# A change to a kernel

A Trainium2 kernel in raw Bass. Each change is traced through the code before it is run; then its result is given, and at the end why.

## The inputs

From the reference program:

~~~python
D_MODEL = 1024
BATCH = 1
SEQ = 256
DEPTH = 2
GRID_W = 64
HEAD_DIM = 128
ATTN_WIDTH = D_MODEL
N_HEADS = ATTN_WIDTH // HEAD_DIM
N_KV_HEADS = 2
GROUP = N_HEADS // N_KV_HEADS
KV_WIDTH = N_KV_HEADS * HEAD_DIM
Q_BLOCK = 128
ROPE_THETA = 10000.0
ROPE_HALF = HEAD_DIM // 2
POOL_WINDOWS = (2, 4, 8, 16)
N_POOL_GROUPS = 4
POOL_WIDTH = D_MODEL // 2
POOL_GROUP_DIM = POOL_WIDTH // N_POOL_GROUPS
IN_COLS = ATTN_WIDTH + 2 * KV_WIDTH + POOL_WIDTH + 2 * D_MODEL
N_PEER_HEADS = 8
PEER_QUERY_DIM = 512
SUBKEY_DIM = PEER_QUERY_DIM // 2
N_KEYS = 128
N_EXPERTS = N_KEYS * N_KEYS
PEER_TOPK = 16
TOKEN_BLOCK = 128
N_ADA = 6
EPS = 1e-6
CTX_LEN = 256
N_HEADS_2 = 16
HEAD_DIM_2 = D_MODEL // N_HEADS_2
D_FF = 2816
N_MIXERS = 2
NA_KH_MAX = 8
NA_KW = 16
NA_QC = 16
NA_KBW = 2 * NA_KW
CONV_W = 3
ROPE_BASE = 10000.0
N_MOD = 9
N_NA_LAYERS = (DEPTH + N_MIXERS - 1) // N_MIXERS
N_CONV_LAYERS = DEPTH // N_MIXERS
DN_ALPHA = (2.0 * DEPTH) ** 0.25
LN_EPS = 1e-6
def setup_inputs(seed=0):
    out = dict(first_inputs(seed))
    for name, value in second_inputs(seed + 1).items():
        if name != "x":
            out[name + "_2"] = value
    return out
def setup_inputs(seed=0):
    import zlib
    import numpy as np
    out = dict(_drawn_inputs(seed))
    spreads = {}
    factors = {'ada_b': 3.935,
     'norm_mix_w': 3.745,
     'q_norm_w': 8.0,
     'k_norm_w': 8.0,
     'pool_scale': 4.09,
     'norm_ffn_w': 2.795,
     'ctx_2': 200.0,
     'ada_b_2': 4.44,
     'na_rpb_2': 64.0,
     'c_ctx_2': 8.0}
    for name, (base, spread) in spreads.items():
        noise = np.random.default_rng([zlib.crc32(name.encode()), seed]).standard_normal(out[name].shape)
        drawn = base * np.exp(spread * noise) if base else spread * noise
        out[name] = jnp.asarray(drawn.astype(out[name].dtype))
    for name, factor in factors.items():
        out[name] = (out[name] * factor).astype(out[name].dtype)
    return out
~~~

## The kernel

This version passes the check below. Parts that the changes do not touch are left out, as marked.

~~~python
from collections import namedtuple
import numpy as np
import concourse.bass as bass
from concourse import mybir
from concourse.alu_op_type import AluOpType as ALU
F32 = mybir.dt.float32
F32R = mybir.dt.float32r
U32 = mybir.dt.uint32
ACT = mybir.ActivationFunctionType
AX = mybir.AxisListType
P = 128
D = 1024
KT = D // P
T = 256
TT = T // P
DEPTH = 2
# ... lines 17 to 45 left out
MIXED_FOLDS = [("fold2", n // 3) if n % 3 == 2 else ("fold1.1", n - n // 3) for n in range(21)] + \
# ... lines 47 to 49 left out
def folds_after():
    out = {}
    def put(stage, units, name, columns):
        assert len(units) == len(columns), (stage, len(units), len(columns))
        for k, column in zip(units, columns):
            out[stage, k] = (name, column)
# ... lines 56 to 71 left out
    one = list(range(6 * KT))
    beside_layer(0, "fold1.0", one[16:48])
    beside_layer(1, "fold1.1", one[16:48])
    two = list(range(DEPTH * 72))
    put("query.1", (5, 9, 13, 17, 21, 25, 29, 30), "fold2", two[40:48])
    place_of = dict(zip(FOLDED_BESIDE_VALUES[0], MIXED_FOLDS))
    for k, (name, column) in place_of.items():
        put("expert_v.0", (k,), name, [column])
    put("expert_v.1", FOLDED_BESIDE_VALUES[1], "fold2", two[EARLY_COLUMNS:21])
# ... lines 81 to 87 stand in the diff
    put("conv_in", range(5, 17, 2), "fold2", two[130:136])
    put("ffn.1.1", rows_of(range(8)), "fold2", two[136:144])
    return out
def plan():
    rows = []
    sources = {}
    placed = 0
    def add(name, units, split, groups=0, source=None, skip=0):
# ... lines 96 to 99 left out
        if source is None:
# ... lines 101 to 105 left out
    for l in range(DEPTH):
# ... lines 107 to 114 left out
        add(f"expert_v.{l}", KEYS, True)
    add("ffn.0.0", 3 * FF_TILES, True, FF_TILES)
    add("ffn.0.0.x", 3 * FF_TILES, True, FF_TILES, source="ffn.0.0")
    add("kv_ctx", 16, True, 8, source="qkv_matrix", skip=8)
# ... lines 119 to 150 left out
        before = ROW_UNITS if name.startswith("w_in") else 0
# ... lines 152 to 183 left out
    at, out = 0, {}
# ... lines 185 to 191 left out
    at, out = 0, {}
# ... lines 193 to 196 left out
class Steps:
    def __init__(self):
        self.n = 0
    def one(self):
# ... lines 201 to 204 left out
        self.at = {}
    def __call__(self, name, k=1):
        self.at[name] = self.at.get(name, 0) + k
        return self.at[name]
def build(nc, ctx, stream, columns, tables, x_in, ctx_in, rpb, c_rows, norm_rows, head_rows, h_spill, c_spill, gate_spill, out):
    stages, order, place, spans, folded_units, fold_at, _ = plan()
# ... lines 211 to 214 left out
    def sb(name, shape, dt=F32):
        return ctx.enter_context(nc.sbuf_tensor(name, shape, dt))
    def sem(name):
        return ctx.enter_context(nc.semaphore(name))
    X = sb("X", [P, KT, T])
    xhl_at = -(-nc.sbuf_base // 32) * 32
    XHL = sb("XHL", [P, KT, 2, T], F32R)
    XH, XL = XHL[:, :, 0, :], XHL[:, :, 1, :]
# ... lines 223 to 230 left out
    AH = nc.alloc_sbuf_tensor_at("AH", [P, 2, T], F32R, offset=side_at + 4 * 6 * T)
    AL = nc.alloc_sbuf_tensor_at("AL", [P, 2, T], F32R, offset=side_at + 4 * 8 * T)
# ... lines 233 to 246 left out
    mean_d = sb("mean_d", [P, P])
# ... lines 248 to 251 left out
        at = 72 * DEPTH if side else 72 * l
# ... lines 253 to 269 left out
        tt, half = CHUNKS[c]
        return XT[:, tt, HALF * half:HALF * (half + 1)]
    def stat(at, n=1):
        return small[:, at:at + n]
    TOTAL, LOCAL, SPREAD, APART, BETWEEN, MEAN, VARIANCE, DEVIATION, INVERSE, OFFSET = (0, 4, 8, 12, 14, 16, 18, 20, 22, 24)
    bank = ctx.enter_context(nc.psum_tensor("bank", [P, 8, 512], F32))
    banks = [bank[:, i, :] for i in range(8)]
# ... lines 277 to 280 left out
    def A(at, n):
        return arena[:, at:at + n]
    def tiles(at, n, w=T):
        return arena[:, at:at + n * w].rearrange("p (n w) -> p n w", w=w)
# ... lines 285 to 287 left out
        at = col_at[name][0]
# ... lines 289 to 295 left out
    PROJ, SQ, QW, ROT, ROPED, RMS = 0, 8192, 10752, 13312, 15872, 18432
# ... lines 297 to 300 left out
    MODUL, ATTNO, MERGED = 12288, 8192, 14336
# ... lines 302 to 310 left out
    CTX, BIAS, X2, TAB2, RMS2 = 0, 2048, 10240, 14336, 16128
    QT, KTL, KTC, TMP, VNAT = 16384, 18432, 22528, 26624, 28672
    ZSQ = VNAT
# ... lines 314 to 319 left out
    first_pair = (XH, XL, XHL[:, :, :, :].rearrange("p k two t -> p k (two t)"))
    second_pair = (X2HL[:, :, 0, :], X2HL[:, :, 1, :], X2HL[:, :, :, :].rearrange("p k two t -> p k (two t)"))
# ... lines 322 to 331 left out
    def heads_of(at, tt, keys=False):
# ... lines 333 to 352 left out
        at = NORM_ROWS[n] + D * which + HALF * half
# ... lines 354 to 383 left out
    squares_ready = sem("squares_ready")
    stat_ready = sem("stat_ready")
    rms_ready = sem("rms_ready")
    m_ready = sem("m_ready")
# ... lines 388 to 393 stand in the diff
    dve_step = sem("dve_step")
    act_step = sem("act_step")
    space_free = sem("space_free")
    x_done = sem("x_done")
# ... lines 398 to 414 left out
    sum_turned = sem("sum_turned")
# ... lines 416 to 435 left out
    evacuated = sem("evacuated")
# ... lines 437 to 472 left out
    OPENED = 2
    PAIR_BANKS, SWAP_BANKS = (4, 0), (0, 1, 2, 3, 6, 7, 6, 7)
# ... lines 475 to 498 left out
    def _(sp):
        seen = Seen()
# ... lines 501 to 515 left out
        for half in range(2):
            part = slice(KT // 2 * half, KT // 2 * (half + 1))
            sp.dma_start(X[:, part, :], x_in[:, part, :]).then_inc(x_loaded[half], 16)
# ... lines 519 to 546 left out
        for st in stages.values():
# ... lines 548 to 576 left out
        for c, (tt, half) in enumerate(CHUNKS):
# ... lines 578 to 581 left out
    def _(pool):
        pool.memset(mean_d[:, :], 1.0 / D).then_inc(constants_set, 1)
# ... lines 584 to 590 left out
        for l in range(DEPTH):
# ... lines 592 to 619 left out
            for n, after in ((0, 2), (1, 5), (2, 30)) if l else ((2, 1), (0, 4), (1, 7)):
                pool.wait_ge(halves_free, SLOTS + 2 * (stages[f"expert_v.{l}"].s + after))
                if n < 2:
                    view, loaded = (c_experts, c_context)[n], experts_c_loaded
                else:
                    view, loaded = c_kept, context_c_loaded if l else kept_c_loaded
                pool.dma_start(view[:, :, :], c_spill[n if n < 2 or l == 0 else 1, :, :]
                               .rearrange("p (n w) -> p n w", w=D // 2)).then_inc(loaded, 16)
        for n in range(2):
            pool.wait_ge(h_stored[n], 16 * KEYS // 2 * DEPTH)
# ... lines 630 to 634 left out
        pool.wait_ge(gate_done, KEYS * DEPTH)
        pool.dma_start(c_ffn, c_spill[0, :, :].rearrange("p (n w) -> p n w", w=D // 2)).then_inc(ffn_c_loaded, 16)
        pool.wait_ge(space_free, DEPTH)
# ... lines 638 to 640 left out
        pool.dma_start(tiles(CTX, KT), ctx_in).then_inc(ctx_loaded, 16)
# ... lines 642 to 655 left out
        for k in range(KT):
            pool.wait_ge(view_step, k + 1)
            pool.tensor_scalar(X[:, k, :], X[:, k, :], view_coef[:, 1, k:k + 1], None, ALU.add).then_inc(view_ready, 1)
# ... lines 659 to 687 left out
    def _(act):
        seen = Seen()
        steps = Steps()
        raws = {}
        def hi(st, k, i=0, per=0):
# ... lines 693 to 706 left out
        def group_done(st, k, i=0, per=0):
            act.wait_ge(halves_free, SLOTS + 2 * (st.s + k + 1) + 2 * per * i)
        def product(st, evacuate=None, a=0, b=None, then=None, opened=False, both=False):
            b = st.units if b is None else b
            def take(k, i, per):
                if evacuate is not None:
                    group_done(st, k, i, per)
                    bank = banks[OPENED + k] if opened and k < 2 else banks[4 + (st.g + k) % 2]
                    evacuate(k + per * i, bank, 2 + st.g + k + 1 + per * i)
            def step(k, i, per):
                hi(st, k + 1, i, per)
                take(k, i, per)
            if opened:
                hi(st, 2)
                take(0, 0, 0)
                take(1, 0, 0)
                a = 2
            count = b - a - (b == st.units)
            rounds = count // 4 if count >= 8 and st.name not in mixed_stages else 0
            if rounds:
                with act.Fori(0, rounds) as i:
                    for k in range(a, a + 4):
                        step(k, i, 4)
            for k in range(a + 4 * rounds, a + count):
                step(k, 0, 0)
            if b == st.units:
                if then is not None:
                    hi(then, 0)
                if both:
                    hi(then, 1)
                take(b - 1, 0, 0)
        acts = [0]
        def second_part(at):
            def evacuate(k, bank, released):
                act.activation(arena[:, bass.ds(at + k * T, T)], bank[:, T:2 * T], ACT.Copy).then_inc(parts_copied, 1)
            return evacuate
        def to_arena(at, func=ACT.Copy, scale=1.0):
# ... lines 744 to 747 left out
        def pairs(st, nin, func, hooks=None, then=None, opened=False):
# ... lines 749 to 766 left out
            def fn(j, i, body):
                if j >= summed_from:
                    act.wait_ge(gate_summed, seen("gate_summed"))
# ... lines 770 to 803 left out
        def operand(ks, source, shift=None, pair=first_pair):
            for k in ks:
                act.wait_ge(m_ready, seen("m_ready"))
                if shift is None:
                    act.activation(pair[0][:, k, :], source[:, k, :], ACT.Copy).then_inc(xh_ready, 1)
                else:
                    act.activation(pair[0][:, k, :], source[:, k, :], ACT.Identity, bias=shift(k)).then_inc(xh_ready, 1)
        def squares(view, sq, semaphore, name, ks=range(KT)):
            for k in ks:
                if name is not None:
                    act.wait_ge(semaphore, seen(name))
                act.activation(A(sq + k * T, T), view[:, k, :], ACT.Square).then_inc(squares_ready, 1)
        def root(bank, dst):
            act.wait_ge(stat_ready, seen("stat_ready"))
            act.activation(dst, bank, ACT.Sqrt, bias=eps[:, 0:1]).then_inc(rms_ready, 1)
        def take_table(func):
            act.activation(small[:, UNREAD:UNREAD + 1], eps[:, 0:1], func)
        def token_root(bank, func, dst, updates=0):
# ... lines 822 to 825 left out
        def copy_sum(st):
            for half in range(2):
                sum_closed(act, st, half)
                act.activation(token_sums[:, 0, HALF * half:HALF * (half + 1)], banks[half][:, :],
                               ACT.Copy).then_inc(sum_copied[0], 1)
# ... lines 831 to 835 left out
        modul = tiles(MODUL, KT)
        for l in range(DEPTH):
            st = stages[f"w_in.{l}"]
            if l == 0:
                take_table(ACT.Sqrt)
                for half in range(2):
                    act.wait_ge(x_loaded[half], 16)
                    for k in range(KT // 2 * half, KT // 2 * (half + 1)):
                        act.activation(A(SQ + k * T, T), X[:, k, :], ACT.Square).then_inc(squares_ready, 1)
                root(banks[6][:, 0:T], rms)
                for k in range(KT):
                    act.wait_ge(m_ready, seen("m_ready"))
# ... lines 848 to 850 left out
                    act.activation(XH[:, k, :], modul[:, k, :], ACT.Copy).then_inc(xh_ready, 1)
# ... lines 852 to 861 left out
            def square_heads(tt, bank, at, n):
                act.activation(A(SQ + tt * TOKEN_HEADS + at, n), bank[:, 0:n], ACT.Square).then_inc(head_squares, 1)
# ... lines 864 to 959 left out
            def square_tile(k, bank, released):
                act.wait_ge(group_free, released)
                act.activation(arena[:, bass.ds(SQ + k * T, T)].unsqueeze(1), X[:, bass.ds(k, 1), :],
                               ACT.Square).then_inc(squares_ready, 1)
# ... lines 964 to 974 left out
            for c in range(4):
                if c == 3:
                    hi(U, 0)
                for tt in range(TT):
                    if tt == 0:
                        act.wait_ge(route_scores, seen("route_scores"))
# ... lines 981 to 990 left out
            for u in range(KEYS):
# ... lines 992 to 1020 left out
                if u in EXP_AT:
                    hi(U, u + 2)
                    act.wait_ge(top_shifted, seen("top_shifted"))
# ... lines 1024 to 1027 left out
            for j in range(2, KEYS):
# ... lines 1029 to 1031 left out
                if k is not None:
                    if k == 0:
                        act.wait_ge(folded, folds_by("fold2", 20))
                    act.wait_ge(m_ready, seen("m_ready"))
# ... lines 1036 to 1042 left out
        ctx_tiles, modul, rms = tiles(CTX, KT), tiles(TMP, KT), A(RMS2, T)
        def shift_of(l, base, side):
            return lambda k: second_mod(l, base + k, base + k + 1, side)
        shift = lambda k: coef[:, 1, k:k + 1]
        def stream_root(bank, updates):
            if updates:
                act.wait_ge(view_ready, KT * updates)
            root(bank, rms)
# ... lines 1051 to 1065 left out
        def boundary(n):
# ... lines 1067 to 1070 left out
            def round_tile(k):
# ... lines 1072 to 1075 left out
                act.activation(XH[:, k, :], modul[:, k, :], ACT.Copy).then_inc(xh_ready, 1)
            round_tile(0)
            round_tile(1)
            for k in range(2, KT):
                if k in MOVED_BY_SCALAR:
                    act.wait_ge(pair_turned, KT // 2 * n + k // 2 + 1)
                    act.activation(modul[:, k, :], turned_tile(n, k), ACT.Identity, bias=coef[:, 1, k:k + 1],
                                   scale=coef[:, 0, k:k + 1]).then_inc(moved_here, 1)
                round_tile(k)
        hooks = {-1: lambda: copy_sum(stages[f"expert_v.{DEPTH - 1}"]), 0: lambda: squares(X, ZSQ, x_done, "x_done"),
                 4: lambda: stream_root(banks[6][:, 0:T], 0)}
        for n in range(4):
            hooks[6 + n] = lambda n=n: operand((2 * n, 2 * n + 1), modul, shift_of(0, 0, 0), second_pair)
        pairs(stages["ffn.0.0"], 2, ACT.Silu, hooks, then=stages["ffn.0.0.x"], opened=True)
# ... lines 1090 to 1098 stand in the diff
            for tt in tts:
                for half in range(2):
                    act.activation(A(VNAT + (tokens + tt) * D + HALF * half, HALF), banks[2 * tt + half][:, :],
                                   ACT.Copy).then_inc(v_ready, 1)
        st = stages["kv_ctx"]
        keep = to_arena(KTC)
        product(st, keep, 0, 1)
        copy_sum(stages["ffn.0.0.x"])
        product(st, keep, 1, 5)
        seen("stat_ready")
        squares(X, ZSQ, centred, "centred", range(0, 4))
        product(st, keep, 5, 6)
        squares(X, ZSQ, centred, "centred", range(4, KT))
        product(st, keep, 6, 8)
        product(st, None, 8, 9)
        stream_root(banks[7][:, 0:T], 1)
        product(st, None, 9, 11)
        for n in range(4):
            product(st, None, 11 + n, 12 + n)
            operand((2 * n, 2 * n + 1), modul, shift, second_pair)
        product(st, None, 15, 16, then=stages["qkv"])
        values(st, 2)
        st = stages["qkv"]
        product(st, to_arena(QT), 0, 16)
        product(st, None, 16, 24, then=stages["na_o"])
        take_table(ACT.Exp)
        before = DEPTH * HEADS
# ... lines 1126 to 1167 left out
        st = stages["conv_o"]
# ... lines 1169 to 1181 left out
    def _(dve):
        seen = Seen()
        steps = Steps()
        tt_op = dve.tensor_tensor
        MUL, ADD, SUB = ALU.mult, ALU.add, ALU.subtract
        def step(ins):
            ins.then_inc(dve_step, steps.one())
        def settle():
            dve.wait_ge(dve_step, steps.n)
        def lo(st, k, i=0, per=0):
# ... lines 1192 to 1226 left out
        def lo_whole(st, k):
            n, q = 2 * (st.s + k), place[st.name, k]
            dve.wait_ge(hi_ready, n + 2)
            high, low = (view[:, n % 4:n % 4 + 2, :].rearrange("p n w -> p (n w)") for view in (wh, wl))
            tt_op(low, raw[:, q % 4, :], high.bitcast(F32), SUB).then_inc(lo_ready, 2)
        def group_done(st, k, i=0, per=0):
            dve.wait_ge(halves_free, SLOTS + 2 * (st.s + k + 1) + 2 * per * i)
        def product(st, evacuate=None, a=0, b=None, then=None, opened=False):
            b = st.units if b is None else b
            def take(k, i, per):
                if evacuate is not None:
                    group_done(st, k, i, per)
                    bank = banks[OPENED + k] if opened and k < 2 else banks[4 + (st.g + k) % 2]
                    evacuate(k + per * i, bank)
            def one(k, i, per):
                lo(st, k + 1, i, per)
                take(k, i, per)
            if opened:
                lo(st, 2)
                take(0, 0, 0)
                take(1, 0, 0)
                a = 2
            count = b - a - (b == st.units)
            rounds = count // 4 if count >= 8 and st.name not in mixed_stages else 0
            if rounds:
                with dve.Fori(0, rounds) as i:
                    for k in range(a, a + 4):
                        one(k, i, 4)
            for k in range(a + 4 * rounds, a + count):
                one(k, 0, 0)
            if b == st.units:
                if then is not None:
                    lo(then, 0)
                take(b - 1, 0, 0)
        def summed(at):
            def evacuate(k, bank):
                dve.wait_ge(parts_copied, seen("parts_copied"))
                part = arena[:, bass.ds(at + k * T, T)]
                tt_op(part, bank[:, 0:T], part, ADD).then_inc(group_free, 1)
            return evacuate
        def residual(factors):
            def evacuate(k, bank):
                dve.scalar_tensor_tensor(X[:, bass.ds(k, 1), :], bank[:, 0:T].unsqueeze(1), factors(k),
                                         X[:, bass.ds(k, 1), :], MUL, ADD).then_inc(group_free, 1)
            return evacuate
        def pairs(st, nin, combine, hooks=None, then=None, opened=False, before_acc=None):
# ... lines 1273 to 1281 left out
            def sums(j):
# ... lines 1283 to 1285 left out
                dve.wait_ge(parts_copied, seen("parts_copied"))
                tt_op(AG[:, j % 2, :], gate[:, 0:T], AG[:, j % 2, :], ADD).then_inc(gate_summed, 1)
                dve.wait_ge(parts_copied, seen("parts_copied"))
                tt_op(AP_[:, j % 2, :], up[:, 0:T], AP_[:, j % 2, :], ADD).then_inc(group_free, 1)
            def middle(j, i, body):
# ... lines 1291 to 1301 left out
                if j >= summed_from:
                    dve.wait_ge(combined, seen("combined"))
# ... lines 1304 to 1341 left out
        def rest(ks, source, shift=None, pair=first_pair):
            for k in ks:
                dve.wait_ge(xh_ready, seen("xh_ready"))
# ... lines 1345 to 1350 left out
        def scaled(ks, src, dst, factor, over=None):
# ... lines 1352 to 1357 left out
        def operand(src, dst, factor, shift, over=None, pair=first_pair):
            scaled((0, 1), src, dst, factor, over)
            for k in range(KT):
                rest((k,), dst, shift, pair)
                if k + 2 < KT:
                    scaled((k + 2,), src, dst, factor, over)
        def invert(rms):
            dve.wait_ge(rms_ready, seen("rms_ready"))
# ... lines 1366 to 1373 left out
        def add_bias(l, which, a, b, sides=1):
# ... lines 1375 to 1378 left out
            else:
                for side in range(sides):
                    view = second_mod(l, a, b, side)
                    step(tt_op(view, view, column(f"ada_b_2.{l}", a, b - a), ADD))
            settle()
        def copy_sum(st):
            for half in range(2):
                sum_closed(dve, st, half)
                dve.tensor_copy(token_sums[:, 1, HALF * half:HALF * (half + 1)], banks[2 + half][:, :])\
                   .then_inc(sum_copied[1], 1)
        def stream_sum(st, factor, view, semaphore):
            copy_sum(st)
            add_turned(factor, view, semaphore)
        def add_turned(factor, view, semaphore):
            for k in range(KT):
                if k % 2 == 0:
                    dve.wait_ge(sum_turned, seen("sum_turned"))
                dve.scalar_tensor_tensor(view[:, k, :], turned_sum(k), factor(k), view[:, k, :], MUL,
                                         ADD).then_inc(semaphore, 1)
        def rest_of_head(k):
            dve.wait_ge(xh_ready, seen("xh_ready"))
# ... lines 1400 to 1416 left out
        X_ = X[:, :, :]
        for l in range(DEPTH):
            shift1, scale1, gate1 = (lambda k, a=a: mod1[:, l, a + k:a + k + 1] for a in (0, 8, 16))
            shift2, _, _ = (lambda k, a=a: mod1[:, l, a + k:a + k + 1] for a in (24, 32, 40))
            modul = tiles(MODUL, KT)
# ... lines 1422 to 1478 left out
            def square_sums(tt, half, keys=False):
                if keys:
                    dve.wait_ge(head_squares, 6 * l + 4 + tt + 1)
                    dve.reduce_sum(A(SQUARE_SUMS + TT * HEADS + KV_HEADS * tt, KV_HEADS),
                                   heads_of(SQ, tt, True).rearrange("p (h w) -> p h w", w=P), AX.X).then_inc(head_sums, 1)
                else:
                    dve.wait_ge(head_squares, 6 * l + 2 * tt + half + 1)
                    dve.reduce_sum(A(SQUARE_SUMS + HEADS * tt + 4 * half, 4),
                                   heads_of(SQ, tt)[:, HALF * half:HALF * (half + 1)].rearrange("p (h w) -> p h w", w=P),
                                   AX.X).then_inc(head_sums, 1)
            def invert_heads(at, width):
                dve.wait_ge(head_rms, seen("head_rms"))
# ... lines 1491 to 1504 left out
            def rotate(tt, keys=False):
                settle()
                tt_op(heads_of(ROT, tt, keys), heads_of(SQ, tt, keys), heads_of(QW, tt, keys), ADD).then_inc(rotated, 1)
# ... lines 1508 to 1618 left out
            def gate_pool(b):
                view = A(PROJ + 24 * T + 512 * b, 512)
                tt_op(view, view, banks[b][:, :], MUL).then_inc(pool_gated, 1)
# ... lines 1622 to 1639 left out
            for h in range(HEADS):
# ... lines 1641 to 1644 left out
                dve.wait_ge(xh_ready, seen("xh_ready"))
# ... lines 1646 to 1649 left out
            def gate_attention(k, bank):
                tt_op(A(ATTNO + k * T, T), bank[:, 0:T], A(PROJ + (16 + k) * T, T), MUL).then_inc(group_free, 1)
# ... lines 1652 to 1654 left out
                tt_op(modul[:, k, :], A(ATTNO + k * T, T), A(PROJ + (24 + k) * T, T), ADD).then_inc(m_ready, 1)
# ... lines 1656 to 1787 left out
            for tt in range(TT):
                dve.wait_ge(top_exp, seen("top_exp"))
# ... lines 1790 to 1800 left out
            for tt in range(TT):
                tokens = slice(tt * P, (tt + 1) * P)
                dve.wait_ge(choices_turned, seen("choices_turned"))
# ... lines 1804 to 1807 left out
            high, low = weight_parts
# ... lines 1809 to 1819 left out
            def close_gates(b):
                dve.wait_ge(lows_copied, first + b + 1)
                part = batch(A(b * HOT, HOT))
                tt_op(part, gate_halves(b)[:, :, 0, :], part, ADD).then_inc(gate_banks_free, 1)
# ... lines 1824 to 1864 left out
            for j in range(2, KEYS):
# ... lines 1866 to 1872 left out
                if (V.name, j) in fold_after:
                    name, n = fold_after[V.name, j]
                    if name == "fold2":
# ... lines 1876 to 1887 left out
                if k is not None:
                    dve.wait_ge(ctx_staged[k % 2], 16 * (k // 2 + 1))
                    staged = HS[:, k % 2, :]
                    dve.tensor_scalar(staged, staged, coef[:, 0, k:k + 1], coef[:, 1, k:k + 1], MUL, ADD)\
                       .then_inc(m_ready, 1)
                k = ctx_tile_at(j, 2) if l else None
                if k is not None:
                    dve.wait_ge(xh_ready, seen("xh_ready"))
# ... lines 1896 to 1898 left out
            if l == 0:
                stream_sum(V, lambda k: mod1[:, 0, 40 + k:41 + k], X_, x_done)
        ctx_tiles, modul, rms = tiles(CTX, KT), tiles(TMP, KT), A(RMS2, T)
        factor, shift = (lambda k: coef[:, 0, k:k + 1]), (lambda k: coef[:, 1, k:k + 1])
        def stream_coefficients(weight, bias=None):
            step(dve.tensor_scalar(view_coef[:, 0, :], column(weight, 0, KT), ALPHA, None, MUL))
            if bias is not None:
# ... lines 1906 to 1908 left out
        def residual_factor(l, base, side, res):
            step(dve.tensor_scalar(scale[:, :], modulation(l, base, 2, side), res, None, MUL))
            settle()
        def gate_factor(l, base, res, n):
# ... lines 1913 to 1927 stand in the diff
            dve.tensor_scalar(part, part, ALPHA, None, MUL).then_inc(ctx_scaled, 1)
        def ffn_combine(j, i, body, bank):
            return tt_op(AP_[:, j % 2, :], AG[:, j % 2, :], bank[:, T:2 * T], MUL)
        lo(stages["ffn.0.0"], 1)
        seen("stat_ready", 2 * DEPTH + 1)
        def last_experts():
            add_turned(lambda k: mod1[:, DEPTH - 1, 40 + k:41 + k], X_, x_done)
        def pieces(at, src, over, shift, pair):
            out = {}
            for n in range(5):
                def piece(n=n):
                    if n:
                        rest((2 * n - 2, 2 * n - 1), modul, shift, pair)
                    if n < 4:
                        scaled((2 * n, 2 * n + 1), src, modul, factor, over)
                out[at + n] = piece
            return out
        def first_coefficients():
# ... lines 1946 to 1952 stand in the diff
        def context_gate():
            add_bias(0, 2, 16, 24, sides=2)
            residual_factor(0, 0, 1, 0.5)
        hooks[15] = context_gate
        hooks[16], hooks[17] = lambda: scale_context(0), lambda: scale_context(1)
        pairs(stages["ffn.0.0"], 2, ffn_combine, hooks, then=stages["ffn.0.0.x"], opened=True, before_acc=last_experts)
        def context_sum():
            dve.wait_ge(ctx_scaled, 2)
            add_turned(factor_of_sum, ctx_tiles, evacuated)
        factor_of_sum = lambda k: scale[:, k:k + 1]
        def context_inverse():
            invert(rms)
            add_bias(0, 2, 24, 40, sides=2)
            operand_coefficients(0, 24, 1, "ln_g.0.0", "ln_b.0.0")
        def context_normed(half):
# ... lines 1968 to 1982 stand in the diff
        st = stages["kv_ctx"]
        product(st, None, 0, 1)
        dve.wait_ge(view_ready, KT)
# ... lines 1986 to 1996 stand in the diff
        invert(rms)
        product(st, None, 9, 11)
        for n, piece in pieces(11, X_, rms, shift, second_pair).items():
            piece()
            product(st, None, n, n + 1, then=stages["qkv"])
        st = stages["qkv"]
        product(st, None, 0, 10)
        def rope2(at, cos, sin, c, n):
            x = tiles(at + 512 * c, 2)
            step(tt_op(tiles(TMP, 2), x, spread(cos, 2), MUL))
            settle()
            dve.wait_ge(swapped, seen("swapped"))
# ... lines 2009 to 2011 left out
            tt_op(x, x, tiles(TMP, 2), ADD).then_inc(roped, 1)
            dve.wait_ge(roped, 5 * DEPTH + n + 1)
# ... lines 2014 to 2021 left out
        before = DEPTH * HEADS
        def maxes2(n):
            t, qb = divmod(n, 2)
            o = 8 * (n % 4)
            for i in range(2):
                bank = banks[PAIR_BANKS[n % 2] + i]
                dve.wait_ge(scores_ready, before + 2 * n + i + 1)
                step(tt_op(bank[:, 0:T], bank[:, 0:T], A(BIAS + (qb * HEADS2 + 2 * t + i) * T, T), ADD))
            for i in range(2):
                dve.wait_ge(dve_step, steps.n - 1)
                step(dve.reduce_max(small[:, o + i:o + i + 1], banks[PAIR_BANKS[n % 2] + i][:, :], AX.X))
# ... lines 2033 to 2117 left out
        def variance(n):
            dve.wait_ge(spread_ready, len(CHUNKS) * (n + 1))
            settle()
            tt_op(stat(VARIANCE, TT), stat(BETWEEN, TT), stat(SPREAD + TT, TT), ADD).then_inc(variance_ready, 1)
# ... lines 2122 to 2125 left out
        def boundary(st, n, then):
# ... lines 2127 to 2132 left out
            for tt, a, b in ((0, 0, T), (1, 0, T), (1, T, D)):
                part = XT[:, tt, a:b]
                dve.tensor_scalar(part, part, stat(MEAN + tt), stat(INVERSE + tt), ADD, MUL).then_inc(normed_second, 1)
            def moved(k):
                dve.wait_ge(pair_turned, KT // 2 * n + k // 2 + 1)
                dve.tensor_scalar(modul[:, k, :], turned_tile(n, k), coef[:, 0, k:k + 1], coef[:, 1, k:k + 1], MUL,
                                  ADD).then_inc(moved_ready, 1)
# ... lines 2140 to 2166 left out
        def shift_base(n, c):
            dve.wait_ge(base_step, len(CHUNKS) * (n - 1) + c + 1)
            _, half = CHUNKS[c]
            tt_op(tokens_of(c), tokens_of(c), norm_row(n - 1, 1, half), ADD).then_inc(base_ready, 1)
        def ffn(name, l, which, n, after=None):
# ... lines 2172 to 2190 left out
        st = stages["conv_in"]
        cu, conv = tiles(CU, KT, T + 2), tiles(CT, KT)
        b_gate, c_gate, hv = tiles(CONV, KT), tiles(CONV + 8 * T, KT), tiles(CONV + 16 * T, KT)
        product(st, None, 0, 4, opened=True)
# ... lines 2195 to 2206 left out
        def convolve(k):
# ... lines 2208 to 2216 left out
            tt_op(modul[:, k, :], conv[:, k, :], b_gate[:, k, :], MUL).then_inc(m_ready, 1)
# ... lines 2218 to 2244 left out
        def finished(c, weighted_at):
            dve.wait_ge(dve_step, weighted_at)
            tt, half = CHUNKS[c]
            dve.scalar_tensor_tensor(tokens_of(c), A(GATED + HALF * c, HALF), stat(INVERSE + tt), norm_row(4, 1, half), MUL,
                                     ADD).then_inc(out_ready, 1)
# ... lines 2250 to 2261 left out
    def _(pe):
        seen = Seen()
# ... lines 2264 to 2320 left out
        def product(st, a=0, b=None, pair=first_pair, opened=False, merged=False):
            b = st.units if b is None else b
            def one(k, i, per):
                if not (opened and k < 4 and per == 0):
                    pe.wait_ge(group_free, st.g + k + 1 + per * i)
                if merged and k:
                    merged_tile(st, k, i, per, banks[4 + (st.g + k) % 2][:, :], pair)
                elif merged:
                    pe.wait_ge(xl_ready, made[st.name])
                    merged_tile(st, k, i, per, banks[4 + (st.g + k) % 2][:, :], pair)
                else:
                    tile(st, k, i, per, banks[4 + (st.g + k) % 2][:, 0:T], pair)
            if opened:
                pe.wait_ge(group_free, st.g + 2)
                if merged:
                    merged_opening(st, [banks[OPENED + c][:, :] for c in range(2)], pair)
                else:
                    opening(st, [banks[OPENED + c][:, 0:T] for c in range(2)], pair, False)
                one(2, 0, 0)
                one(3, 0, 0)
                a = 4
            elif a == 0:
                one(0, 0, 0)
                a = 1
            rounds = (b - a) // 4 if b - a >= 8 else 0
            if rounds:
                with pe.Fori(0, rounds) as i:
                    for k in range(a, a + 4):
                        one(k, i, 4)
            for k in range(a + 4 * rounds, b):
                one(k, 0, 0)
# ... lines 2352 to 2360 left out
        def token_rows(st, k, i, per, j, first, final, by_tokens=False):
            for half in range(2):
                n = 2 * (st.s + k) + half
                pe.wait_ge(lo_ready, n + 1 + 2 * per * i)
                for tt in range(TT):
                    out = banks[2 * tt + half][:, :]
                    high, low = AH[:, j, tt * P:(tt + 1) * P], AL[:, j, tt * P:(tt + 1) * P]
                    pe.matmul(out, high, wh[:, n % 4, :], start=first, stop=False)
                    pe.matmul(out, high, wl[:, n % 4, :], start=False, stop=False)
                    last = pe.matmul(out, low, wh[:, n % 4, :], start=False, stop=final)
# ... lines 2371 to 2395 left out
        def value_rows(st, a, b, pair):
            for k in range(a, b):
                kt = k - (st.units - KT)
                for half in range(2):
                    n = 2 * (st.s + k) + half
                    pe.wait_ge(lo_ready, n + 1)
                    for tt in range(TT):
                        out, at = banks[2 * tt + half][:, :], slice(tt * P, (tt + 1) * P)
                        high, low = pair[0][:, kt, at], pair[1][:, kt, at]
                        pe.matmul(out, high, wh[:, n % 4, :], start=kt == 0, stop=False)
# ... lines 2406 to 2412 stand in the diff
            hooks = hooks or {}
            summed_from = SUMMED_FROM.get(st.name, count)
            def first(j, i, body):
                g = st.g + j + 1
                pe.wait_ge(group_free, g + 1 + body * i)
                for c in range(nin):
                    k = nin + j * per + c if j >= 0 else c
# ... lines 2420 to 2423 left out
            def last(j, i, body, start=False, final=False):
                pe.wait_ge(act_ready, acts[0] + j + 1 + body * i)
                token_rows(st, min(nin + j * per + nin, count * per - 1), i, body * per, j % 2, start, final,
                           st.name in BOUNDARIES)
            if opened:
# ... lines 2429 to 2433 left out
            else:
                first(-1, 0, 0)
            if -1 in hooks:
                hooks[-1]()
# ... lines 2438 to 2445 stand in the diff
            loops = (count - 1 - peeled) // body
            with pe.Fori(0, loops) as i:
                for b in range(peeled, peeled + body):
                    first(b, i, body)
# ... lines 2450 to 2455 left out
        def turn_sum():
            for half in range(2):
                n = seen("sum_copied")
# ... lines 2459 to 2464 left out
                    if o % 2:
                        last.then_inc(sum_turned, 1)
        def column_mean(view, bank, semaphore, name):
            for k in range(KT):
# ... lines 2469 to 2474 stand in the diff
        def mean_square(sq, bank):
            column_mean(tiles(sq, KT), bank, squares_ready, "squares_ready")
        def plain_rows():
            for k in range(KT):
# ... lines 2479 to 2488 left out
        for l in range(DEPTH):
            mean_square(SQ, banks[6])
# ... lines 2491 to 2584 left out
            def add_square(k):
                pe.wait_ge(squares_ready, seen("squares_ready"))
# ... lines 2587 to 2592 left out
            add_square(KT - 1).then_inc(stat_ready, 1)
# ... lines 2594 to 2610 left out
            U, V = stages[f"expert_u.{l}"], stages[f"expert_v.{l}"]
# ... lines 2612 to 2622 left out
            for u in range(KEYS):
                pe.wait_ge(group_free, U.g + u + 1)
                tile(U, u, 0, 0, banks[4 + (U.g + u) % 2][:, 0:T], first_pair)
                if u == 0:
                    pe.wait_ge(route_evacuated, 8 * (l + 1))
                if u == TURN_AT:
                    for tt in range(TT):
                        pe.wait_ge(choices_ready, seen("choices_ready"))
# ... lines 2631 to 2639 left out
                token_rows(V, j, i, 2, j % 2, start, final)
            row(0, start=True)
            with pe.Fori(0, KEYS // 2 - 1) as i:
                for j in (1, 2):
                    row(j, i)
# ... lines 2645 to 2668 stand in the diff
                pe.wait_ge(tables_loaded, 16 * (DEPTH + 1))
            if n >= 6:
                pe.wait_ge(turned_used, n - 1)
            pe.matmul(banks[SWAP_BANKS[n]][:, :], swap2, A(at + 512 * c, 512), start=True, stop=True).then_inc(swapped, 1)
        st = stages["qkv"]
        product(st, 0, 10, second_pair)
# ... lines 2675 to 2678 left out
        product(st, 10, 16, second_pair)
        pe.wait_ge(turned_used, 4)
        value_rows(st, 16, 18, second_pair)
        pe.wait_ge(rms_ready, 2 * DEPTH + 3)
# ... lines 2683 to 2686 left out
        value_rows(st, 18, 21, second_pair)
        swap(KTL, 2, 6)
        swap(KTL, 3, 7)
        value_rows(st, 21, 23, second_pair)
        before = DEPTH * HEADS
# ... lines 2692 to 2725 left out
        pe.wait_ge(roped, 5 * DEPTH + 5)
        scores2(0)
        value_rows(stages["qkv"], 23, 24, second_pair)
        pe.wait_ge(roped, 5 * DEPTH + 8)
# ... lines 2730 to 2740 left out
        def projection_rows(st, a, b):
            for k in range(a, b):
                pe.wait_ge(xl_ready, made[st.name] - KT + k + 1)
                for half in range(2):
                    n = 2 * (st.s + k) + half
                    pe.wait_ge(lo_ready, n + 1)
                    for tt in range(TT):
                        out, at = banks[2 * tt + half][:, :], slice(tt * P, (tt + 1) * P)
                        high, low = XH[:, k, at], XL[:, k, at]
# ... lines 2750 to 2793 left out
    at, n = table_places()
    out = np.zeros((P, n), np.float32)
    def put(name, value):
        a, w = at[name]
        out[:, a:a + w] = value
# ... lines 2799 to 2805 left out
        half = d // (2 * quarter)
# ... lines 2807 to 2842 left out
    stages, _, _, _, _, fold_at, placed = plan()
    stream = np.empty((placed, P, UNIT), np.float32)
    def put(name, units):
        at = stages[name].source
        stream[at:at + len(units)] = units
# ... lines 2848 to 2876 left out
    at = stages["qkv"].source + 2 * KT
# ... lines 2878 to 2883 left out
    at, n = column_places()
    out = np.empty((P, n), np.float32)
    def put(name, v):
        a, w = at[name]
        out[:, a:a + w] = np.asarray(v).reshape(w, P).T
# ... lines 2889 to 2935 left out
~~~

## The check

Each version is built for the chip and then run in the instruction-level simulator with its race detector on. The run must end, and the outputs must be finite and agree with the reference within bounds. A version can fail by a data race, a semaphore race, a deadlock, NaN or inf, wrong values, a read of memory that it has not written, or a refusal by the build. The simulator fills memory that was never written with NaN and refuses most reads of bytes that still belong to an earlier tile.

## Change 1, to the kernel above

~~~diff
--- before.py
+++ after.py
@@ -81,7 +81,7 @@
     put("ffn.0.0", rows_of((2, 3, 4) + tuple(range(10, 21))), "fold2", two[21:35])
     put("ffn.0.0.x", rows_of(range(21)), "fold2", two[35:40] + two[48:64])
     put("ffn.0.0.x", [3 + 3 * j for j in (1, 2, 3, 4, 7)], "fold2", two[64:69])
-    put("kv_ctx", (5, 6, 7, 10), "fold2", two[69:73])
+    put("kv_ctx", (5, 6, 8, 10), "fold2", two[69:73])
     put("qkv", (0, 1, 2, 3, 5, 7, 9, 11, 15, 17, 19, 21), "fold2", two[73:85])
     put("ffn.0.1", sorted(rows_of(range(21)) + [3 + 3 * j for j in (2, 4, 6)]), "fold2", two[85:109])
     put("ffn.1.0", rows_of(range(21)), "fold2", two[109:130])
@@ -388,6 +388,7 @@
     xh_ready = sem("xh_ready")
     xl_ready = sem("xl_ready")
     centred = sem("centred")
+    tiles_summed = sem("tiles_summed")
     act_fn = sem("act_fn")
     ah_ready = sem("ah_ready")
     act_ready = sem("act_ready")
@@ -1090,9 +1091,9 @@
         def context_squares():
             seen("stat_ready")
             squares(ctx_tiles, ZSQ, centred, "centred")
-        hooks = {-1: lambda: copy_sum(stages["ffn.0.0"]), 1: context_squares, 4: lambda: stream_root(banks[7][:, 0:T], 1)}
+        hooks = {-1: lambda: copy_sum(stages["ffn.0.0"]), 2: context_squares, 5: lambda: stream_root(banks[7][:, 0:T], 1)}
         for n in range(4):
-            hooks[8 + n] = lambda n=n: operand((2 * n, 2 * n + 1), modul, shift)
+            hooks[9 + n] = lambda n=n: operand((2 * n, 2 * n + 1), modul, shift)
         pairs(stages["ffn.0.0.x"], 2, ACT.Silu, hooks, then=stages["kv_ctx"])
         def values(st, tokens, tts=range(TT)):
             group_done(st, st.units - 1)
@@ -1913,15 +1914,26 @@
             if n:
                 dve.wait_ge(gate_ready, n)
             dve.tensor_scalar(scale[:, :], modulation(l, base, 2, 0), res, None, MUL).then_inc(gate_column, 1)
-        def centre(view, tile_wise=True):
-            dve.wait_ge(stat_ready, seen("stat_ready"))
-            for k in range(KT):
+        def centre(view, ks=range(KT)):
+            if ks[0] == 0:
+                dve.wait_ge(stat_ready, seen("stat_ready"))
+                seen("stat_ready")
+            for k in ks:
                 tt_op(view[:, k, :], view[:, k, :], banks[6][:, 0:T], SUB).then_inc(centred, 1)
-            seen("stat_ready")
         def update_view(ks, updated=view_step):
             for k in ks:
                 dve.scalar_tensor_tensor(X[:, k, :], X[:, k, :], view_coef[:, 0, k:k + 1], rms, MUL, MUL)\
                    .then_inc(updated, 1)
+        def sum_tiles(view):
+            low, half, one = tiles(ZSQ, KT // 2), tiles(ZSQ, KT // 4), tiles(ZSQ, 1)
+            step(tt_op(low, view[:, 0:KT // 2, :], view[:, KT // 2:KT, :], ADD))
+            settle()
+            step(tt_op(half, half, low[:, KT // 4:KT // 2, :], ADD))
+            settle()
+            tt_op(one, one, half[:, 1:2, :], ADD).then_inc(tiles_summed, 1)
+        def sum_squares(n):
+            dve.wait_ge(squares_ready, KT * (2 * DEPTH + n))
+            sum_tiles(tiles(ZSQ, KT))
         def scale_context(n):
             dve.wait_ge(ctx_loaded, 16)
             part = A(CTX + KT * T // 2 * n, KT * T // 2)
@@ -1946,7 +1958,7 @@
             operand_coefficients(0, 0, 0, "final_norm")
             stream_coefficients("final_norm")
             invert(rms)
-        hooks = {-1: lambda: copy_sum(stages[f"expert_v.{DEPTH - 1}"]), 5: first_coefficients}
+        hooks = {-1: lambda: copy_sum(stages[f"expert_v.{DEPTH - 1}"]), 2: lambda: sum_squares(1), 5: first_coefficients}
         hooks.update(pieces(6, X_, rms, lambda k: second_mod(0, k, k + 1), second_pair))
         for n in range(4):
             hooks[11 + n] = lambda n=n: update_view((2 * n, 2 * n + 1), view_ready)
@@ -1968,15 +1980,21 @@
             part = ctx_tiles[:, KT // 2 * half:KT // 2 * (half + 1), :]
             step(tt_op(part, part, spread(rms, KT // 2), MUL))
             settle()
-        hooks = {-1: lambda: copy_sum(stages["ffn.0.0"]), 0: lambda: centre(ctx_tiles), 5: context_inverse, 6: lambda: context_normed(0), 7: lambda: context_normed(1)}
-        hooks.update(pieces(8, ctx_tiles, None, shift, first_pair))
+        hooks = {-1: lambda: copy_sum(stages["ffn.0.0"]), 0: lambda: sum_tiles(ctx_tiles), 1: lambda: centre(ctx_tiles),
+                 3: lambda: sum_squares(2), 6: context_inverse, 7: lambda: context_normed(0), 8: lambda: context_normed(1)}
+        hooks.update(pieces(9, ctx_tiles, None, shift, first_pair))
+        last_piece = hooks.pop(13)
         def masked(n):
             dve.wait_ge(bias_loaded, 16 * TT * 2 * 4)
             dve.wait_ge(tables_loaded, 16 * (DEPTH + 1))
             part = A(BIAS, TT * HEADS2 * T).rearrange("p (n c) -> p n c", c=GRID_W)[:, n * eighth:(n + 1) * eighth, :]
             step(tt_op(part, part, spread(mask, eighth), ADD))
         eighth = TT * HEADS2 * ROWS // 8
-        for n in range(8):
+        def last_piece_and_mask():
+            last_piece()
+            masked(0)
+        hooks[13] = last_piece_and_mask
+        for n in range(1, 8):
             hooks[13 + n] = lambda n=n: masked(n)
         pairs(stages["ffn.0.0.x"], 2, ffn_combine, hooks, then=stages["kv_ctx"], before_acc=context_sum)
         residual_factor(0, 0, 0, 0.5)
@@ -1986,11 +2004,17 @@
         copy_sum(stages["ffn.0.0.x"])
         product(st, None, 1, 2)
         add_turned(factor_of_sum, X_, evacuated)
-        product(st, None, 2, 4)
+        product(st, None, 2, 3)
+        sum_tiles(X_)
+        product(st, None, 3, 4)
         operand_coefficients(0, 24, 0, "ln_g.0.0", "ln_b.0.0")
         stream_coefficients("ln_g.0.0", "ln_b.0.0")
-        centre(X_)
-        product(st, None, 4, 8)
+        centre(X_, range(0, 4))
+        product(st, None, 4, 5)
+        centre(X_, range(4, KT))
+        product(st, None, 5, 7)
+        sum_squares(3)
+        product(st, None, 7, 8)
         add_bias(0, 2, 40, 48)
         gate_factor(0, 24, 1.0, 0)
         product(st, None, 8, 9)
@@ -2406,7 +2430,8 @@
                         pe.matmul(out, high, wl[:, n % 4, :], start=False, stop=False)
                         last = pe.matmul(out, low, wh[:, n % 4, :], start=False, stop=kt == KT - 1)
                     last.then_inc(halves_free, 1)
-        def pairs(st, nin, hooks=None, pair=first_pair, before_acc=None, opened=False):
+        def pairs(st, nin, hooks=None, pair=first_pair, before_rows=None, opened=False):
+            before_rows = before_rows or {}
             count = FF_TILES
             body = 4
             per = nin + 1
@@ -2438,8 +2463,8 @@
             peeled = max([0] + list(hooks) + [summed_from if summed_from < count else 0]) + 1
             for j in range(peeled):
                 first(j, 0, 0)
-                if j == 0 and before_acc is not None:
-                    before_acc()
+                if j in before_rows:
+                    before_rows[j]()
                 last(j, 0, 0, start=j == 0)
                 if j in hooks:
                     hooks[j]()
@@ -2469,6 +2494,9 @@
                 pe.wait_ge(semaphore, seen(name))
                 last = pe.matmul(bank[:, 0:T], mean_d[:, :], view[:, k, :], start=k == 0, stop=k == KT - 1)
             last.then_inc(stat_ready, 1)
+        def mean_of_sum(bank):
+            pe.wait_ge(tiles_summed, seen("tiles_summed"))
+            pe.matmul(bank[:, 0:T], mean_d[:, :], A(ZSQ, T), start=True, stop=True).then_inc(stat_ready, 1)
         def keep_busy(n, bank):
             for _ in range(n):
                 pe.matmul(bank[:, 0:P], mean_d[:, :], mean_d[:, :], start=True, stop=True)
@@ -2645,24 +2673,18 @@
             row(KEYS - 1, final=True)
             if l == 0:
                 turn_sum()
-        ctx_tiles, X_ = tiles(CTX, KT), X[:, :, :]
-        def sum_read():
-            pe.wait_ge(evacuated, seen.at["evacuated"])
-        pairs(stages["ffn.0.0"], 2, {-1: turn_sum, 3: lambda: mean_square(ZSQ, banks[6])},
-              before_acc=lambda: pe.wait_ge(x_done, KT * DEPTH), opened=True)
-        def context_mean():
-            column_mean(ctx_tiles, banks[6], evacuated, "evacuated")
-            sum_read()
-        pairs(stages["ffn.0.0.x"], 2,
-              {-1: turn_sum,
-               3: lambda: mean_square(ZSQ, banks[7])}, second_pair, context_mean)
+        pairs(stages["ffn.0.0"], 2, {-1: turn_sum, 3: lambda: mean_of_sum(banks[6])},
+              before_rows={0: lambda: pe.wait_ge(x_done, KT * DEPTH)}, opened=True)
+        pairs(stages["ffn.0.0.x"], 2, {-1: turn_sum, 4: lambda: mean_of_sum(banks[7])}, second_pair,
+              {0: lambda: pe.wait_ge(evacuated, KT), 1: lambda: mean_of_sum(banks[6])})
         st = stages["kv_ctx"]
         product(st, 0, 1)
         turn_sum()
-        product(st, 1, 3)
-        column_mean(X_, banks[6], evacuated, "evacuated")
-        product(st, 3, 8)
-        mean_square(ZSQ, banks[7])
+        product(st, 1, 4)
+        pe.wait_ge(evacuated, 2 * KT)
+        mean_of_sum(banks[6])
+        product(st, 4, 8)
+        mean_of_sum(banks[7])
         value_rows(st, 8, 16, first_pair)
         def swap(at, c, n):
             if n == 0:
~~~

### Trace

1. Hunks in order.
 - `put("kv_ctx", ...)`: fold column 71 moves from unit 7 to unit 8. There are still four units for `two[69:73]`.
 - New semaphore `tiles_summed`.
 - ACT hooks of ffn.0.0.x: `context_squares` moves 1→2, `stream_root` 4→5, operands 8..11→9..12.
 - DVE: `centre` takes `ks`. New `sum_tiles` works in arena ZSQ, and new `sum_squares(n)` waits on `squares_ready`.
 - DVE hooks: ffn.0.0 gains 2. In ffn.0.0.x, 0 is the sum, 1 the centring, 3 the squares, 6..8 the norm, and 9..13 the pieces, with 13 also masking.
 - DVE kv_ctx: sum, split centring, squares sum.
 - PE: `before_acc` becomes the dict `before_rows`. `mean_of_sum` does one matmul into bank 6 or 7, and the column means over eight tiles go.

2. The fold. `zip` asserts equal lengths: (5, 6, 8, 10) against columns 69..72 is 4 and 4. `add_bias(0, 2, 40, 48)` in this stage reads columns below 48, so a later column 71 does not affect it. The fold body is left out. Nothing printed breaks.

3. Arithmetic of `sum_tiles`, KT = 8. `low` is ZSQ tiles 0..3 = view 0..3 + view 4..7. `half` is tiles 0..1, added to `low[:, 2:4, :]`. `one` is tile 0 plus `half[:, 1:2, :]`. Shapes are [P,4,T], [P,2,T], [P,1,T], all fp32 in SBUF, which is legal on VectorE. With the view at ZSQ itself, the first op writes exactly over its first input and reads tiles 4..7 apart from it. `settle()` separates op 1 from 2 and 2 from 3, and the third signals `tiles_summed`. The single matmul with `mean_d` = 1/D over A(ZSQ, T) is the same mean as eight accumulated ones.

4. Is the squares count right? `sum_squares(1)` waits for 8·(4+1) = 40. Each layer issues 8 squares for the first norm and 8 from `square_tile`, so two layers give 32; ffn.0.0's eight make 40. The later waits, 48 and 56, match `context_squares` and the two kv_ctx calls of four. ACT is the producer, so reading all eight ZSQ tiles is ordered by that wait.

5. Does `stat_ready` bookkeeping survive? `centre` formerly used `seen` once before and once after its loop. It now uses both at `ks[0] == 0`; `centre(X_, range(4, KT))` uses none. The advance is still two per centring, and PE still raises one per mean.

6. Could the new hooks wait in a circle? ffn.0.0: ACT squares at 0, DVE sums at 2, PE means after row 3, ACT takes the root at 4, DVE inverts at 5. ffn.0.0.x: DVE sums at 0, PE means before row 1, DVE centres at 1, ACT squares at 2, DVE sums at 3, PE means after row 4, ACT root at 5, DVE inverts at 6. Each consumer follows its producer.
 kv_ctx: DVE makes lo for unit 3, sums, makes lo 4; PE does units 1..3, then the mean. DVE centres 0..3, makes lo 5, centres 4..7; ACT squares tiles 0..3 after take(4) and 4..7 after take(5). DVE then makes lo 6 and 7, sums, and makes lo 8. PE needs only lo 7 before `mean_of_sum(banks[7])`. No circle in the printed lines.

7. ZSQ reuse. Before `sum_tiles(ctx_tiles)` overwrites ZSQ, PE has read its tile 0 for ffn.0.0. That matmul raised `stat_ready`, ACT's root waited for it, and `invert(rms)` on DVE waited on `rms_ready`: ordered. ACT's squares overwrite ZSQ only after `centred`, which follows DVE's wait on `stat_ready` from the mean matmul, itself after `tiles_summed`. Ordered in all three uses.

8. What went with the removed column means? PE formerly waited `evacuated` tile by tile and raised `stat_ready`; DVE's `centre` began by waiting `stat_ready`. That chain also told DVE that its own `add_turned` writes had landed. PE keeps `pe.wait_ge(evacuated, KT)` before row 0 and `2 * KT` in kv_ctx, so turned sums are safe from PE overwriting them. The new first reader of the view is DVE itself, though. What orders it?

9. Trace kv_ctx on DVE: `add_turned(factor_of_sum, X_, evacuated)` issues eight `scalar_tensor_tensor` writes to X[:, 0..7, :], each raising `evacuated` (8 → 16). Then `product(st, None, 2, 3)`: count is 1, one(2), that is `lo(st, 3)` with no evacuation. Then `sum_tiles(X_)` issues `tt_op(low, view[:, 0:KT // 2, :], view[:, KT // 2:KT, :], ADD)`, reading all eight tiles. No printed DVE wait names `evacuated`. `settle()` comes after that read, and counts `dve_step`, which `add_turned` does not raise.

10. Could `lo(st, 3)` close it indirectly? Its body is left out. In the printed ACT sequence, hi 3 comes from `product(st, keep, 1, 5)`, which has no wait on `evacuated`. PE first waits `2 * KT` after unit 3 itself, which needs this very lo 3. The slot it reuses was read by unit 1, whose lo came before `add_turned`. So neither engine can carry the later completions back to DVE before the read.

11. Is queue order on VectorE enough? The Trainium skill, on VectorE, says that the drain between two ops does not make a same-engine read-after-write safe, and that a semaphore is needed; it does report that one intervening op hid the stale data on the chip. Here `lo` intervenes. The kernel's own practice is stricter: `maxes2` issues two adds and then waits `dve_step, steps.n - 1` for the first, though the second add stands between. Likewise `dve.wait_ge(view_ready, KT)` and `dve.wait_ge(ctx_scaled, 2)` order DVE against DVE writes. A race detector that goes by semaphores finds X written and read unordered.

12. The context sum has the same form: `context_sum` runs `add_turned(factor_of_sum, ctx_tiles, evacuated)`, and hook 0 runs `sum_tiles(ctx_tiles)`. Where `before_acc` and hook 0 sit in DVE's `pairs` is left out, so whether a row's completion intervenes is not decidable. If none does, this one is met earlier; the kind is the same.

13. Remaining places: `hooks.pop(13)` exists, since pieces run 9..13, and masks 0..7 occupy 13..20. Banks 6 and 7 stay apart from products on 4/5 and rows on 0..3.

14. Weighing: counts, arithmetic and waits between engines hold. The one open access is `sum_tiles` reading tiles that `add_turned` just wrote on the same engine with no wait on `evacuated`. The forecast is a data race on X, or on the context tiles before it. The remaining doubt is whether the detector accepts in-order DVE work separated by `lo`.

Verdict before the run: it fails with a data race (chance of passing: 21 in 100).

### Result

The version failed with a data race.

~~~text
RaceCondition: Single-core race (core 0)
READ(X) without proper synchronization with prior op WRITE(X) which is DVE instruction #4304, but this READ is only synchronized with DVE instructions through #4301.
Prior Instruction I-22001 : DVE TensorScalarPtr wait:S[sum_turned]>=13 out=[dt.float32@X_set:[[2048, 128], [1, 256]]] in=[dt.float32@bank_set:[[4096, 128], [1, 256]], dt.float32@scale_set:[[8, 128], [1, 1]], dt.float32@X_set:[[2048, 128], [1, 256]]] op0=AluOpType.mult reverse0=False op1=AluOpType.add reverse1=False apply_transpose=False is_tensor_scalar_addr=False is_scalar_tensor_tensor=True is_tensor_tensor_scan=False negate_second_output=False  update:S[evacuated]++1
Current Instruction I-22016 : DVE TensorTensor out=[dt.float32@arena_set+28672:[[32768, 128], [1, 1024]]] in=[dt.float32@X_set:[[2048, 128], [1, 1024]], dt.float32@X_set+1024:[[2048, 128], [1, 1024]]] op=AluOpType.add  update:S[dve_step]++1
~~~

## Trying a fix

Step 9 found it: I-22001 is `add_turned` writing X tile 0 (`sum_turned` >= 13 opens the fourth turned sum), I-22016 the first add of `sum_tiles(X_)`, ordered only through #4301. DVE needs `evacuated` at 2 * KT there; step 12's context sum gets KT likewise.

~~~diff
--- before.py
+++ after.py
@@ -1972,4 +1972,5 @@
             dve.wait_ge(ctx_scaled, 2)
             add_turned(factor_of_sum, ctx_tiles, evacuated)
+            dve.wait_ge(evacuated, KT)
         factor_of_sum = lambda k: scale[:, k:k + 1]
         def context_inverse():
@@ -2006,4 +2007,5 @@
         add_turned(factor_of_sum, X_, evacuated)
         product(st, None, 2, 3)
+        dve.wait_ge(evacuated, 2 * KT)
         sum_tiles(X_)
         product(st, None, 3, 4)
~~~

Eight context writes raise `evacuated` to 8 and eight writes of X to 16, the counts PE already waits for, so both waits cover every tile that `sum_tiles` reads. Each wait stands after its own increments in DVE's order, hence no new circle. The remaining risk is a second fault later in the change that this race hid, such as the moved fold or the split centring; the traced counts and reuse of ZSQ make that less likely. Chance of passing: 84 in 100.

The patched version passed the check.

The run confirms that the patched version passes the check; it was not run on a chip. The wait at `2 * KT` orders all eight writes of X before DVE's read and cures the fault. The wait in `context_sum` was not tested alone, and the message did not name that read, so its need is unproven. The patch keeps all of the change.

## Why change 1 failed

The code and message give the deciding rule: issue order on DVE does not order a read after a DVE write; a semaphore wait or an explicit drain must cover it. Before the change, PE's `column_mean(X_, ...)` waited on `evacuated`, raised `stat_ready`, and `centre` waited for that.

Harm on a chip is unclear: the Trainium skill's VectorE page says that the drain does not make a same-engine read-after-write safe, yet in its measured cases one intervening op removed the stale read, and here the op of `lo(st, 3)` likely intervenes.

The trace in hindsight. The forecast was right, by the right cause. Steps 8 to 11 decided it. Two steps give a wrong reason. In step 2 the equal lengths are checked by the `assert` in `put`, not by `zip`. In step 7 ACT's squares wait on `centred` in two uses only: in ffn.0.0 they wait on `x_done`, and no tile sum precedes them there.

Step 10 rested on the left-out body of `lo`; the message's ordering limit settles it. Step 14's doubt is settled too: the detector does not accept DVE queue order with work between.

Step 12's suspicion rested on the left-out placing of `before_acc`. The message names X, not the arena, so the context read was likely already ordered; the lines that would show by which wait are left out.

To carry over. When work moves from one engine to another, check whether a wait removed with it was also what ordered an engine's own earlier writes before its later reads. Where no other wait or explicit drain still covers those writes, the read needs one that does, as here the wait on `evacuated`.
